# A change to a kernel

A Trainium2 kernel in raw Bass. Each change is traced through the code before it is run; then its result is given, and at the end why.

## The inputs

From the reference program:

~~~python
D_MODEL = 1024
BATCH = 1
SEQ = 256
DEPTH = 2
HEAD_DIM = 64
MIX_WIDTH = D_MODEL
GROUP_WIDTH = MIX_WIDTH // 2
N_HEADS = GROUP_WIDTH // HEAD_DIM
CONV_WIDTH = 31
MOBA_BLOCK = 256
MOBA_TOPK = 3
MOBA_Q_CHUNK = 32
NSA_KV_HEADS = 2
NSA_KV_WIDTH = NSA_KV_HEADS * HEAD_DIM
NSA_CMP_LEN = 32
NSA_CMP_STRIDE = 16
NSA_CMP_HIDDEN = 256
NSA_SEL_BLOCK = 64
NSA_TOPN = 16
NSA_WINDOW = 512
NSA_Q_CHUNK = 64
NSA_FORCE = 1e4
SWA_KV_HEADS = 2
SWA_KV_WIDTH = SWA_KV_HEADS * HEAD_DIM
SWA_WINDOW = 128
BAND_Q_BLOCK = 128
EPS = 1e-6
NEG = -1e30
TINY = 1e-30
EVEN_SIZES = (GROUP_WIDTH, GROUP_WIDTH, GROUP_WIDTH, GROUP_WIDTH, GROUP_WIDTH, GROUP_WIDTH, GROUP_WIDTH)
ODD_SIZES = (GROUP_WIDTH, NSA_KV_WIDTH, NSA_KV_WIDTH, NSA_KV_WIDTH, NSA_KV_WIDTH, NSA_KV_WIDTH,
             NSA_KV_WIDTH, 3 * N_HEADS, GROUP_WIDTH, GROUP_WIDTH, SWA_KV_WIDTH, SWA_KV_WIDTH, GROUP_WIDTH)
EVEN_IN = sum(EVEN_SIZES)
ODD_IN = sum(ODD_SIZES)
DEPTH_2 = 1
RET_HEADS = 4
RET_DK = 256
def setup_inputs(seed=0):
    out = dict(first_inputs(seed))
    for name, value in second_inputs(seed + 1).items():
        if name != "x":
            out[name + "_2"] = value
    return out
def setup_inputs(seed=0):
    import zlib
    import numpy as np
    out = dict(_drawn_inputs(seed))
    spreads = {}
    factors = {'norm_g': 4.363,
     'a_conv_b': 3.586,
     'a_ln_g': 8.0,
     'a_ln_b': 8.0,
     'b_qnorm_g': 8.0,
     'b_knorm_g': 8.0,
     'c_qnorm_g': 8.0,
     'c_knorm_cmp_g': 8.0,
     'c_knorm_slc_g': 8.0,
     'c_knorm_win_g': 8.0,
     'c_pos_k': 8.0,
     'c_pos_v': 35.793,
     'c_k_b1': 8.0,
     'c_k_b2': 37.169,
     'c_v_b1': 35.309,
     'c_v_b2': 22.521,
     'd_qnorm_g': 8.0,
     'd_knorm_g': 8.0,
     'd_sinks': 41.216,
     'norm1_g_2': 5.464,
     'ret_gn_g_2': 37.312,
     'ret_gn_b_2': 36.731,
     'norm2_g_2': 17.156,
     'norm_f_g_2': 24.008,
     'rel_bias_2': 27.355}
    for name, (base, spread) in spreads.items():
        noise = np.random.default_rng([zlib.crc32(name.encode()), seed]).standard_normal(out[name].shape)
        drawn = base * np.exp(spread * noise) if base else spread * noise
        out[name] = jnp.asarray(drawn.astype(out[name].dtype))
    for name, factor in factors.items():
        out[name] = (out[name] * factor).astype(out[name].dtype)
    return out
~~~

## The kernel

This version passes the check below. Parts that the changes do not touch are left out, as marked.

~~~python
import numpy as np
import concourse.bass as bass
from concourse import mybir
from contextlib import ExitStack
F32 = mybir.dt.float32
F32R = mybir.dt.float32r
ALU = mybir.AluOpType
ACT = mybir.ActivationFunctionType
AX = mybir.AxisListType
P = 128
S = 256
TT = S // P
D = 1024
KD = D // P
GW = 512
HD = 64
NH = 8
TAPS = 31
NCMP = 15
RH, RDK, RDV = 4, 256, 512
AG, AH = 3, 4
EPS = 1e-6
GN_EPS = 1e-5
LINE = 384
# ... lines 25 to 33 left out
ARENA = 18568
# ... lines 35 to 38 left out
OD_ONE = dict(kcvc=((512, 256),), kskw=((768, P), (1024, P)), vsvw=((896, P), (1152, P)), vdgt=((2456, P), (1280, 24)),
              kd=((2328, P),))
IN2 = dict(rq=0, rk=1024, rv=2048, rg=4096, ga=10752, gb=11776)
IN2_ATT = 6144
PAIRED = ("qc0", "qc1", "qd0", "qd1", "zc0", "zc1", "zd0", "zd1")
RET_FILL = [x.split() for x in ("aq0_0 aq0_1", "ak0_0 ak0_1", "aq1_0 aq1_1", "ak1_0", "ak1_1", "aq2_0 aq2_1", "av0", "av1", "av2")]
BEFORE_NORM = dict(x1=("kcvc", "kskw"), x2=("ak2_0", "ak2_1"), x3=("f1_0", "f1_1"))
# ... lines 46 to 53 stand in the diff
GATED = [f"rg{i}" for i in range(8)] + [f"ga{i}" for i in range(4)] + [f"gb{i}" for i in range(4)]
FILL_A = [[GATED[2 * i], "/", GATED[2 * i + 1]] for i in range(7)] + [["gb2", "/", "gb3.0", "/", "gb3.1"]]
ADA_FIRST = ("ad2a", "ad2b", "ad3a", "ad3b")
ADA_VECTOR = ("ad4a", "ad5a", "ad4b", "ad5b", "ad6a", "ad7a", "ad6b", "ad7b")
ADA_LATE = tuple(f"ad{g}{x}" for g in range(8, 12) for x in "ab")
# ... lines 59 to 76 left out
    own = lambda names: [(n, [n]) for n in names]
# ... lines 78 to 112 left out
    bank, uses, last, count = {}, {}, {}, {}
# ... lines 114 to 116 left out
        last[b], count[b] = n, uses[g] + 1
# ... lines 118 to 131 left out
    at, before, last = [], [], {}
# ... lines 133 to 165 left out
        before = RAW_BEFORE[WEIGHT_AT[u]]
# ... lines 167 to 191 left out
ONES_AT = CONV_AT + 4 * TAPS
IDENT_AT = ONES_AT + P
SINKS_AT = IDENT_AT + P
EPS_AT = SINKS_AT + NH
N_COLS = EPS_AT + 1
SMALL = dict(halves=P, kw2=4 * HD, vw2=2 * HD, vb2=2 * HD, rel=AG * AH)
# ... lines 198 to 217 left out
UNITS = attention_units()
# ... lines 219 to 224 left out
NORMS = ["x0", "bq0", "bq1", "bk0", "bk1", "x1", "kskw", "qc0", "qc1", "qd0", "cmp", "qd1", "kd", "x2", "x3", "xf"]
NORM_AT = {n: i for i, n in enumerate(NORMS)}
STREAM = {n: i for i, n in enumerate(n for n in NORMS if n[0] == "x")}
# ... lines 228 to 232 left out
def mixer_kernel(nc, a, out):
    ctx = ExitStack()
    with ctx:
        sems = {}
        def sem(name):
            if name not in sems:
                sems[name] = ctx.enter_context(nc.semaphore(name))
            return sems[name]
        def sb(name, shape, dt=F32):
            return ctx.enter_context(nc.sbuf_tensor(name, shape, dt))
        def over(name, under, at, shape):
            return nc.alloc_sbuf_tensor_at(name, shape, F32R, offset=nc.lookup_mloc(under).addr + 4 * at)
# ... lines 245 to 265 left out
        dil_bias = sb("dil_bias", [P, AG, AH, S])
# ... lines 267 to 269 left out
        rstd = sb("rstd", [P, 512])
# ... lines 271 to 275 left out
        arena = sb("arena", [P, ARENA])
        ones, ident, sinks, eps = (cols[:, at:at + n] for at, n in ((ONES_AT, P), (IDENT_AT, P), (SINKS_AT, NH), (EPS_AT, 1)))
        at = np.cumsum([0] + list(SMALL.values())).tolist()
        halves, kw2, vw2, vb2, rel = (small[:, at[i]:at[i + 1]] for i in range(len(SMALL)))
        kw2, vw2, vb2, rel = cut(kw2, 2 * HD), cut(vw2, HD), vb2[0:NCMP], rel[0:32]
# ... lines 281 to 296 left out
        stream_rstd = rstd[:, 352:356]
# ... lines 298 to 319 left out
        av = place(4096, AG, 2, GW)
        gaT, gbT = place(8192, 8, S), place(10240, 8, S)
        aqT, akT = place(12288, AG, AH * S), place(15360, AG, AH * S)
        mT = place(4096, 8, S)
# ... lines 324 to 329 stand in the diff
        yret_lo = over("yret_lo", arena, 0, [P, 16, S])
        yret_hi = over("yret_hi", arena, 12288, [P, 2, AG, AH * S])
        x_gain = dict(x1=over("x_gain_one", prob2, HALF_LINE, [P, 2, KD, S]), x2=over("x_gain_two", prob2, HALF_LINE, [P, 2, KD, XSTEP]),
                      x3=over("x_gain_three", arena, 12032 + HALF_LINE, [P, 2, KD, XSTEP]))
        att_hi = over("att_hi", arena, 7168, [P, AH, S])
        att_lo = over("att_lo", wide, 1024, [P, AH, S])
        hid_hi = over("hid_hi", arena, 0, [P, 32, S])
        hid_lo = over("hid_lo", arena, 8192, [P, 32, S])
        raw_slots = [raw[:, i] for i in range(NRAW)] + [probT[:, 0:UNIT], arena[:, LATE_AT:LATE_AT + UNIT]] + \
            [arena[:, EARLY_AT + UNIT * i:EARLY_AT + UNIT * (i + 1)] for i in range(len(EARLY))] + \
            [arena[:, at:at + UNIT] for at in (12288, 14336, 0, 2048)] + [wide[:]] + \
# ... lines 341 to 362 left out
        st = ctx.enter_context(nc.psum_tensor("sums", [P, 512], F32))
        sc = [ctx.enter_context(nc.psum_tensor(f"scores{i}", [P, 512], F32)) for i in range(2)]
# ... lines 365 to 372 left out
        first_in, setup_in = sem("first_in"), sem("setup_in")
# ... lines 374 to 430 left out
        class Steps:
            def __init__(self, eng, name):
                self.eng, self.sem, self.n = eng, sem(name), 0
            def did(self, ins):
                ins.then_inc(self.sem, 1)
                self.n += 1
# ... lines 437 to 440 left out
        def _(sp):
# ... lines 442 to 445 left out
            for u in LOADS[1:]:
# ... lines 447 to 461 left out
                elif u in ADA_VECTOR:
# ... lines 463 to 465 left out
                    elif at == 4:
                        sp.wait_ge(h_ready, KD * (STREAM["x2"] + 1))
# ... lines 468 to 500 left out
                if u == "rv0a":
# ... lines 502 to 504 left out
                    sp.dma_start(dil_bias[:].rearrange("p g h j -> p (g h) j"), skew).then_inc(sem("dil_in"), 16)
# ... lines 506 to 510 left out
        def _(pool):
# ... lines 512 to 514 left out
            def high(u):
                n, m = WEIGHT_AT[u], SPLIT_AT[u]
                pool.wait_ge(proj_ready, GROUP_AT["zc0"] + 1 if u == SHARED_HI[0] else LAST_READ[SPLIT[HI_BEFORE[m]]] + 1)
# ... lines 518 to 520 left out
            def low(u):
# ... lines 522 to 524 left out
                for i, at in enumerate(quarters(u)):
                    if u in PLACED:
                        pool.wait_ge(sem("hi_pool"), 4 * PLACED.index(u) + i + 1)
                    nc.gpsimd.tensor_tensor(lo_slots[RAW_AT[n]][:, at], raw_slots[RAW_AT[n]][:, at],
                                            hi_slots[HI_AT[m]][:, at].bitcast(F32), ALU.subtract).then_inc(lo_ready, 1)
            for u in SPLIT:
# ... lines 531 to 538 left out
                if u == "wo1_3":
                    for n in range(2):
                        pool.wait_ge(proj_ready, GROUP_AT["zd1"] + 1)
# ... lines 542 to 544 left out
                        nc.gpsimd.tensor_tensor(fl(parts[:, 1, 2 * n:2 * n + 2]), fl(yT1[:, 2 * n:2 * n + 2]), fl(parts[:, 0, 2 * n:2 * n + 2]).bitcast(F32),
                                                ALU.subtract).then_inc(sem("y_low_pool"), 1)
# ... lines 547 to 550 left out
            pool.wait_ge(sem("last_rstd"), 1)
# ... lines 552 to 554 left out
        def _(pe):
# ... lines 556 to 561 left out
            def end(last):
                last.then_inc(proj_ready, 1)
                state["filled"] += 1
# ... lines 565 to 578 left out
            def plain(name, src, wait=None, ks=range(KD), fresh=True, done=True):
# ... lines 580 to 583 left out
                todo = [(k, j) for k in ks for j in range(n)] if wait else [(k, j) for j in range(n) for k in ks]
                for i, (k, j) in enumerate(todo):
                    if wait and j == 0:
                        wait(k)
                    first = fresh and (k == ks[0] if not wait else i == 0)
                    last = nc.tensor.matmul(b[:, S * j:S * j + S], w[:, k, P * j:P * j + P], src[:, k, :], start=first,
                                            stop=done and (k == ks[-1] if not wait else i == len(todo) - 1))
                if done:
                    end(last)
            def features(name, hi, lo, chunks, wait=None):
# ... lines 594 to 599 left out
                by_k = wait is not None and name[:2] not in ("wr", "f2")
                if by_k:
                    todo.sort(key=lambda x: x[1])
                for i, (j, k, whi, wlo, u, in_unit) in enumerate(todo):
                    first = i == 0 or not by_k and todo[i - 1][0] != j
                    stop = i == len(todo) - 1 or not by_k and todo[i + 1][0] != j
                    if wait is not None and (todo[i - 1][1] != k if by_k and i else j == 0):
# ... lines 607 to 615 left out
            def project(name, fresh=None):
                wait = None if fresh is None else lambda k: pe.wait_ge(h_ready, KD * fresh + k + 1)
# ... lines 618 to 621 left out
            def two_units(names, stretches, pair=None, done=True):
                pair = pair or dict(banks=[None, None])
                for stretch in stretches:
                    ks, products, wait = stretch
# ... lines 626 to 646 left out
            every = ((0, 0), (1, 0), (0, 1))
            def convolved(lo, hi):
                return [((2 * c, 2 * c + 1), every, lambda k, n=n: pe.wait_ge(y_ready, n + 1)) for n, c in enumerate(Y_ORDER) if lo <= n < hi]
# ... lines 650 to 698 left out
            def keep_running(n):
                for _ in range(n):
                    nc.tensor.matmul(pt[:, 0:P], ident, ident, start=True, stop=True)
            def column_sums(k, first, stop):
                for t in range(TT):
                    at = S * k + P * t
# ... lines 705 to 716 stand in the diff
                state["norm"] += 1
                pe.wait_ge(norm_sq, norms_before(name) + 1)
                pe.wait_ge(norm_var, n)
                if NORMS[n - 1] in STREAM:
                    pe.wait_ge(norm_done, n)
                if name in COLUMNS:
                    for i in range(4):
# ... lines 724 to 726 left out
                        last = nc.tensor.matmul(st[:, 2 * i:2 * i + 2], sq[:, S * c + P * t:S * c + P * t + P],
                                                cut(halves[:], HD)[:, :, 0], start=True, stop=True)
                    last.then_inc(norm_sum, 1)
                else:
                    nc.tensor.matmul(st[:, 0:w], halves[:], sq[:, 0:w], start=True, stop=True).then_inc(norm_sum, 1)
# ... lines 732 to 749 left out
                    for group in key_groups("kd" if part == "d" else "kskw"):
# ... lines 751 to 816 left out
            def token_sums(done):
                nc.tensor.matmul(st[:, 0:S], ones[:], wide[:, 1024:1024 + S], start=True, stop=True).then_inc(sem(done), 1)
            def between(name):
# ... lines 820 to 829 left out
                elif name[:2] == "H:":
                    n, halves = int(name[2]), [int(name[4:])] if name[4:] else [0, 1]
                    ready = lambda k, n=n: pe.wait_ge(sem("y_low_pool"), n + 1)
                    state["pair"] = two_units(("wo1_0", "wo1_1"), [([2 * n + x for x in halves], every, ready)], state["pair"] if n else None, done=False)
# ... lines 834 to 839 left out
                elif "." in name:
                    chunk(*name.split("."))
                elif name[1] != ":":
                    project(name)
# ... lines 844 to 850 stand in the diff
                if src is not None:
                    w = whole(name)
                    for k in ks:
                        last = nc.tensor.matmul(dst, w[:, k, c:c + P], src[:, k, :], start=k == 0, stop=k == KD - 1)
                else:
                    whi, wlo = weight(name)
                    for k in ks:
# ... lines 858 to 931 left out
            state["norm"] += 1
            chunk("ug0", "0", src=x_scaled)
            stream_spread("x0")
# ... lines 935 to 946 stand in the diff
            project("bk0")
            head_sums("bq1")
            project("bk1")
# ... lines 950 to 1066 left out
            pe.wait_ge(*evacuated(last_in(2, "zc0")))
# ... lines 1068 to 1133 left out
            for name in BRANCHES:
                i = int(name[2])
                if name[1] == "r":
                    wait = (lambda k: pe.wait_ge(y_ready, 6 + k // 2 + 1)) if i == 0 else None
                    features(name, None, yret_lo, [[(f"{name}{x}", 0, 0)] for x in "ab"], wait)
# ... lines 1139 to 1152 left out
            for i in range(8):
                wait = (lambda k: pe.wait_ge(sem("hid_ready"), k // 2 + 1)) if i == 0 else None
                features(f"f2_{i}", hid_hi, hid_lo, [[(f"f2_{i}a", 0, 0), (f"f2_{i}b", 0, 16)]], wait)
                if i == KD - 1:
                    pe.wait_ge(norm_done, NORM_AT["xf"])
                    pe.wait_ge(sem("sq_total"), len(BEFORE_NORM) + 1)
                    column_sums(0, True, False)
            keep_running(2)
            pe.wait_ge(stream_sq, squares_of("xf", KD - 1))
            column_sums(KD - 1, False, True).then_inc(norm_sum, 1)
# ... lines 1163 to 1169 stand in the diff
            state = dict(hi=0)
            def passing(name, most=len(SPLIT)):
                while state["hi"] < most:
# ... lines 1173 to 1178 left out
                    old = GROUP_AT["wr0"] - 1 if v in HI_MORE else -1 if HI_BEFORE[m] is None else LAST_READ[SPLIT[HI_BEFORE[m]]]
# ... lines 1180 to 1204 left out
            def head_squares(name, dst):
# ... lines 1206 to 1212 left out
                else:
                    nc.scalar.activation(dst, b[:, 0:w], ACT.Copy).then_inc(free_of(name), 1)
            def root(name):
# ... lines 1216 to 1219 left out
                if name in STREAM:
                    act.wait_ge(norm_sum, NORM_AT[name] + 1)
                    act.wait_ge(norm_done, NORM_AT[name])
                    nc.scalar.activation(stream_rstd, st[:, 0:4], ACT.Sqrt, bias=eps, scale=1.0 / D).then_inc(norm_sqrt, 1)
# ... lines 1224 to 1234 left out
            def high_parts(name, shift):
                n = STREAM[name]
                for k in range(KD):
                    act.wait_ge(h_full, KD * (n - 1) + k + 1)
                    h = h_bank(k) if n == 1 else wide[:, S * k:S * k + S]
                    if shift is None:
                        nc.scalar.activation(parts[:, 0, k, :], h, ACT.Copy).then_inc(h_hi, 1)
# ... lines 1242 to 1258 left out
            def scale_bias(part, at, qt):
# ... lines 1260 to 1262 left out
                elif part == "d":
                    act.wait_ge(const_in, 16 * 2)
                    act.wait_ge(sc_free, [u for u in PART["c"] if UNITS[u][4:6] == (at, 0) and UNITS[u][2]][-1] + 1)
# ... lines 1266 to 1271 left out
            def transposed_out(u, rounds):
                part, step, br, last_br, at, qt, n = UNITS[u]
                m = 3 if part == "a" else 4
                for r in rounds:
# ... lines 1276 to 1284 left out
                    nc.scalar.activation(pT(u, br, r)[0:w, 0:m, :], cut(transposed(u, r)[0:w, 0:P * m], P), ACT.Copy).then_inc(pt_ready, 1)
            two = lambda t, i: fl(t[:, 2 * i:2 * i + 2])
            hi_of = lambda i: fl(parts[:, 0, 2 * i:2 * i + 2])
            def between(name):
# ... lines 1289 to 1293 left out
                elif name == "L:centre":
                    act.wait_ge(sem("ln_centred"), 1)
                    nc.scalar.activation(wide[:, 1024:2048], fl(yT0[:, 0:4]), ACT.Square).then_inc(sem("ln_sq"), 1)
                elif name == "L:var":
                    act.wait_ge(sem("ln_var"), 1)
                    nc.scalar.activation(rstd[:, 0:S], rstd[:, 0:S], ACT.Sqrt).then_inc(sem("ln_sqrt"), 1)
# ... lines 1300 to 1323 left out
            def attention(units, fill, begun=0):
                for u in units[begun:1]:
                    exps(u)
                for i, u in enumerate(units):
# ... lines 1328 to 1341 left out
                    if UNITS[u][0] == "a":
                        operand_high([(yret_piece(j), yretT[:, 2 * j:2 * j + 2], [(sem("rg_done"), j + 1), (sc_ready, PART["a"][2 * (j // AG) + 1] + 1)])
# ... lines 1344 to 1363 left out
            def operand_high(pieces):
                for i, (dst, src, wait) in enumerate(pieces):
                    for w in wait:
                        act.wait_ge(*w)
                    nc.scalar.activation(dst, src, ACT.Copy).then_inc(y_hi, 1)
# ... lines 1369 to 1374 left out
            act.dma_start(small[:], a["small"]).then_inc(setup_in, 16)
            root("x0")
            act.wait_ge(sem("silu_c_zero"), 1)
            act.wait_ge(sem("run_up"), 1)
            nc.scalar.activation(silu_c[:, :, 0], col("c_2", 0, 8), ACT.Silu).then_inc(sem("silu_c_ready"), 1)
            table(ACT.Sigmoid)
            passing("uv1", SPLIT_AT["ug1"] + 1)
# ... lines 1382 to 1387 stand in the diff
            copy_out("ug1", tmp[:, 1], fn=ACT.Sigmoid)
            table(ACT.Sqrt)
            head_squares("bq0", fl(bqT[:, 0:2]))
            head_squares("bq1", fl(bqT[:, 2:4]))
# ... lines 1392 to 1405 left out
            def output_parts(layer, stream, gain, shift):
# ... lines 1407 to 1416 left out
                for i in range(4):
# ... lines 1418 to 1430 left out
                    nc.scalar.activation(fl(xT[:, 2 * i:2 * i + 2]), bank(name)[:], ACT.Copy).then_inc(sem("x_stored"), 1)
# ... lines 1432 to 1439 left out
            nc.scalar.activation(sq[:, 0:512], arena[:, L + 2048:L + 2560], ACT.Square).then_inc(norm_sq, 1)
# ... lines 1441 to 1446 left out
            nc.scalar.activation(vs, values[:, :, 0:P], ACT.Copy).then_inc(sem("vs_ready"), 1)
            nc.scalar.activation(vw, values[:, :, P:2 * P], ACT.Copy).then_inc(free_of("vsvw"), 1)
# ... lines 1449 to 1453 left out
            nc.scalar.activation(vd, b[:, :, 0:P], ACT.Copy).then_inc(sem("vd_ready"), 1)
# ... lines 1455 to 1461 left out
            def hidden_copy(v, group):
                b = ready(group, v == 0)
                nc.scalar.activation(hid_row[:, v, :], b[:, 0:2 * P], ACT.Copy).then_inc(free_of(group), 1)
# ... lines 1465 to 1516 left out
            for h in range(RH):
# ... lines 1518 to 1523 left out
                for half in range(2):
# ... lines 1525 to 1529 left out
                    last.then_inc(free_of(f"rt{h}_{half}"), 1)
# ... lines 1531 to 1543 left out
            def gained(k):
                nc.scalar.activation(h32[:, k, :], xT[:, k, :], ACT.Copy, scale=col("norm_f_g_2", k)).then_inc(sem("x_gained"), 1)
            for i in range(16):
# ... lines 1547 to 1558 left out
                nc.scalar.activation(two(hid_hi, i), src, ACT.Square if i < 2 else ACT.Copy).then_inc(sem("hid_high"), 1)
            for i in range(8):
                passing(f"f2_{i}")
                if i == 0:
                    act.wait_ge(*evacuated("f2_0"))
                    act.wait_ge(norm_done, NORM_AT["xf"])
                    nc.scalar.activation(st[:, S:2 * S], xT[:, 0, :], ACT.Square).then_inc(stream_sq, 1)
                else:
                    stream_squares(i, i + 1, f"f2_{i}")
                if i < KD - 1:
# ... lines 1569 to 1576 stand in the diff
            act.wait_ge(sem("stored"), 64)
        @block.vector
        def _(dve):
            own = Steps(dve, "dve_step")
# ... lines 1581 to 1584 left out
            def variance(name):
# ... lines 1586 to 1588 left out
                if name in K_NORMS:
                    V.tensor_scalar(rstd_of(name), st[:, 0:8], 1.0 / HD, EPS, ALU.mult, ALU.add).then_inc(norm_var, 1)
# ... lines 1591 to 1593 left out
                if name in Q_NORMS:
                    V.tensor_scalar(rstd_of(name), st[:, 0:8], HD * EPS, None, ALU.add).then_inc(norm_var, 1)
                    return
                V.tensor_scalar(rstd[:, 0:w], st[:, 0:w], 1.0 / HD, EPS, ALU.mult, ALU.add).then_inc(norm_var, 1)
            def stream_norm(name, gain, shift=None, pair=None):
                n = STREAM[name]
                full = lambda k: h_bank(k) if n == 1 else wide[:, S * k:S * k + S]
                def low(k):
                    dve.wait_ge(h_hi, KD * (n - 1) + k + 1 + 4 * (n == 1 and k < 4))
                    h, hi = full(k), parts[:, 0, k, :].bitcast(F32)
                    if shift is None:
                        V.tensor_tensor(parts[:, 1, k, :], h, hi, ALU.subtract).then_inc(h_ready, 1)
# ... lines 1606 to 1609 left out
                V.reciprocal(stream_rstd, stream_rstd).then_inc(norm_var, 1)
                dve.wait_ge(sem("stream_spread"), n + 1)
                spread = st[:, S:2 * S]
                if name == "xf":
                    for i in range(3):
                        dve.wait_ge(sem("x_gained"), 2 * i + 2)
                        V.tensor_tensor(cut(wide[:, 512 * i:512 * i + 512], S), h32[:, 2 * i:2 * i + 2],
                                        spread.unsqueeze(1).broadcast_to([P, 2, S]), ALU.mult).then_inc(sem("scaled"), 1)
# ... lines 1618 to 1653 left out
            def keys_out(group, src, dst, gain):
                dve.wait_ge(*evacuated(src))
                b = ready(group)
                ins = V.scalar_tensor_tensor(dst, b[:, 0:dst.shape[-1]], col(gain), dst, ALU.mult, ALU.mult)
# ... lines 1658 to 1660 left out
            def score_max(u):
# ... lines 1662 to 1694 left out
                for i in range(4) if part == "b" or part == "c" and br == 0 else ():
# ... lines 1696 to 1699 left out
                    ins = V.scalar_tensor_tensor(e[:, i, 0:n], sc[f][:, S * bi:S * bi + n],
# ... lines 1701 to 1710 left out
                top = st[:, S + 12 + 4 * (u % 3):S + 12 + 4 * (u % 3) + 4]
                own.did(V.tensor_reduce(top, e[:, :, 0:n], AX.X, ALU.max, negate=True))
                own.settle()
                V.tensor_scalar(s[:, 4:8], top, 1e28, None, ALU.min).then_inc(mx_ready, 1)
            def normalise(u):
# ... lines 1716 to 1722 stand in the diff
                    own.settle()
                    own.did(V.tensor_tensor(factor, s[:, 8:12], factor, ALU.add))
                    own.settle()
                if part == "c" and br == 0:
                    own.did(V.tensor_scalar(factor, s[:, 8:8 + m], 1e-30, None, ALU.max))
                    own.settle()
                own.did(V.reciprocal(factor, factor if part == "d" or part == "c" and br == 0 else s[:, 8:8 + m]))
                own.settle()
                if part == "a":
                    V.tensor_scalar(e[:, 0:AG, 0:n], e[:, 0:AG, 0:n], factor, None, ALU.mult).then_inc(p_ready, 1)
# ... lines 1733 to 1739 left out
            def mixed_out(u):
                part, step, br, last_br, at, qt, n = UNITS[u]
                dve.wait_ge(pv_ready, step + 1)
                if part == "a":
                    hi, lo = att_hi[:, at, P * qt:P * qt + P], att_lo[:, at, P * qt:P * qt + P]
                    own.did(V.tensor_copy(hi, po[:, 0:P]))
                    own.settle()
                    V.tensor_tensor(lo, po[:, 0:P], hi.bitcast(F32), ALU.subtract).then_inc(po_free, 1)
                    return
                y, c = dict(b=(yT0, 4), c=(yT1, 0), d=(yT1, 4))[part]
                gate = dict(b="zb", c="zc", d="zd")[part] + str(at)
                dve.wait_ge(*evacuated(gate))
                y = y[:, c + 2 * at:c + 2 * at + 2, P * qt:P * qt + P]
                to = y if part == "c" else cut(sc[at][:], S)[:, :, P * qt:P * qt + P]
                V.scalar_tensor_tensor(to, cut(po[:, 0:S], P), 0.5, y, ALU.mult, ALU.mult).then_inc(po_free, 1)
# ... lines 1755 to 1769 left out
            def mod_out(name, lo, hi):
                b = cut(ready(name)[:, 0:4 * (hi - lo)], 4)
                for c in range(4):
                    rows = slice(HROW * c, HROW * c + HROW)
                    ins = V.tensor_tensor(mod[rows, lo:hi], b[rows, :, c], col("b_ada_2", lo, hi - lo)[rows], ALU.add)
# ... lines 1775 to 1779 left out
            def between(name):
                if name[:2] == "ad":
                    ada_out(name)
                elif name == "modA":
# ... lines 1784 to 1786 left out
                    V.tensor_tensor(gain1[:], st[:, S + 24:S + 32], col("norm1_g_2", 0, 8), ALU.mult).then_inc(sem("gain_ready"), 1)
                elif name[0] == "z":
                    gate_out(name)
                elif name == "kd":
                    keys_out("sp_kd", "kd", kdT, "d_knorm_g")
                elif name in ("L:mean", "sq"):
                    src = fl(y_a)
# ... lines 1794 to 1796 left out
                    else:
                        own.settle()
                    own.did(V.tensor_tensor(wide[:, 1024:1536], src[:, 0:512], src[:, 512:1024], ALU.add))
                    own.settle()
# ... lines 1801 to 1809 stand in the diff
                    V.tensor_scalar(rstd[:, 0:S], st[:, 0:S], 1.0 / GW, EPS, ALU.mult, ALU.add).then_inc(sem("ln_var"), 1)
                elif name == "L:scale":
                    dve.wait_ge(sem("ln_sqrt"), 1)
                    own.did(V.reciprocal(st[:, 0:S], rstd[:, 0:S]))
                    own.settle()
                    V.tensor_tensor(y_a, y_a, every(st[:, 0:S]), ALU.mult).then_inc(sem("ln_scaled"), 1)
# ... lines 1816 to 1823 left out
            def attention(units, fill):
                score_max(units[0])
                score_max(units[1])
                for i, u in enumerate(units):
# ... lines 1828 to 1832 left out
                    if i and UNITS[u - 1][3]:
                        mixed_out(u - 1)
                    if UNITS[u][0] == "a":
                        operand_low([(yret_lo[:, 2 * j:2 * j + 2], yretT[:, 2 * j:2 * j + 2], yret_piece(j)) for j in YRET_AFTER.get(i, ())])
                mixed_out(units[-1])
            every = lambda ap: ap.unsqueeze(1).broadcast_to([P, 4, S])
            y_a = yT0[:, 0:4]
            def narrow_attention(units, fill, ending=lambda: None):
# ... lines 1841 to 1850 stand in the diff
                        between(name)
                if UNITS[units[-2]][3]:
                    mixed_out(units[-2])
                ending()
                mixed_out(units[-1])
            def operand_low(pieces):
                for dst, src, hi in pieces:
                    state["y"] += 1
                    dve.wait_ge(y_hi, state["y"])
                    V.tensor_tensor(dst, src, hi.bitcast(F32), ALU.subtract).then_inc(y_ready, 1)
# ... lines 1861 to 1877 left out
            V.reciprocal(stream_rstd, stream_rstd).then_inc(norm_var, 1)
            dve.wait_ge(sem("stream_spread"), 1)
# ... lines 1880 to 1882 left out
            for k in range(KD):
                V.tensor_tensor(h_zero[:, k, :], x_scaled[:, k, :], st[:, S:2 * S], ALU.mult).then_inc(h_ready, 1)
            V.tensor_copy(bn[:, 0, 9:10], st[:, S:S + 1]).then_inc(norm_done, 1)
# ... lines 1886 to 1888 left out
            def padded(i):
                dve.wait_ge(*evacuated(f"uv{i}"))
                dve.wait_ge(*((sem("ug0_gate"), 1) if i == 0 else evacuated("ug1")))
                V.tensor_tensor(hpad[:, 2 * i:2 * i + 2, TAPS - 1:], cut(tmp[:, i], S), cut((sc[1], po)[i][:], S), ALU.mult) \
                    .then_inc(sem("hpad_ready"), 1)
                dve.wait_ge(sem("hpad_ready"), i + 1)
            def taps(i, lo, hi):
                for tap in range(lo, hi):
                    for c in (2 * i, 2 * i + 1):
                        y, h = (sc[0], po)[i][:, S * (c % 2):S * (c % 2) + S], hpad[:, c, tap:tap + S]
                        if tap == 0:
                            own.did(V.tensor_scalar(y, h, conv_col(c, 0), col("a_conv_b", c), ALU.mult, ALU.add))
# ... lines 1901 to 1906 stand in the diff
                b = ready(f"dl{g}")
                V.tensor_tensor(line[:, g, :], b[0:AH, 0:LINE], linemask[:, g, :], ALU.add).then_inc(free_of(f"dl{g}"), 1)
            for g in range(AG):
                dve.wait_ge(*evacuated(f"dl{g}"))
            V.tensor_copy(bn[0:AH, 1, 9:10], sc[0][0:AH, 0:1]).then_inc(sem("line_ready"), 1)
            padded(1)
            taps(0, 12, TAPS)
            for i, name in enumerate(("bq0", "bq1")):
# ... lines 1915 to 1963 left out
            def shift_low(name, shift):
                edge = x_gain[name][:, :, :, S:XW]
                dve.wait_ge(sem("gain_high"), gain_parts_of(name, -1))
                V.tensor_tensor(edge[:, 1], mod[:, shift:shift + KD].unsqueeze(2).broadcast_to([P, KD, 2]), edge[:, 0].bitcast(F32),
                                ALU.subtract).then_inc(sem("gain_parts"), 1)
            def gained_low(name, gain, i, src):
                dve.wait_ge(stream_sq, squares_of(name, 2 * i))
                for k in (2 * i, 2 * i + 1) if i else (1,):
                    ins = V.tensor_tensor(wide[:, 0:S] if k == KD - 1 else st[:, S:2 * S], wide[:, S * k:S * k + S], st[:, S:2 * S], ALU.add)
# ... lines 1973 to 1978 left out
                for j in range(2):
                    k = 2 * i + j
                    V.scalar_tensor_tensor(x_gain[name][:, 1, k, 0:S], bank(src)[:, S * j:S * j + S], gain[:, k:k + 1],
                                           x_gain[name][:, 0, k, 0:S].bitcast(F32), ALU.mult, ALU.subtract).then_inc(sem("gain_parts"), 1)
                V.tensor_copy(bn[:, 1, 9:10], bank(src)[:, 0:1]).then_inc(free_of(src), 1)
            def pair_out(name, i, dst):
                dve.wait_ge(proj_ready, GROUP_AT[BEFORE_NORM[name][i]] + 1)
                for j in range(2):
                    own.did(V.tensor_copy(pair_shift(i, j), pair_bank(i, j)[:, S:S + 1]))
                    V.tensor_tensor(dst[:, S * j:S * j + S], pair_bank(i, j)[:, 0:S], rstd[:, 0:S], ALU.mult).then_inc(sem("pair_scaled"), 1)
# ... lines 1989 to 1993 left out
            def half_rows(units, j, silu, rows, used):
                n = WEIGHT_AT[units[j]]
                dve.wait_ge(raw_in[RAW_AT[n]], raw_target(n))
                for k in range(4):
                    for i in range(2):
# ... lines 1999 to 2002 left out
                        else:
# ... lines 2004 to 2007 left out
                            ins = V.scalar_tensor_tensor(total, w, c, total, ALU.mult, ALU.add)
# ... lines 2009 to 2018 left out
            def late_half(j):
                half_rows(ADA_LATE, j, late_silu, st, sem("late_used"))
                if j % 2:
                    at = 16 * (4 + j // 2)
                    flipped_sums(st, tmp[:, 0], sem("late_flipped"), j // 2 + 1, late_table[:, at:at + 16], sem("late_table"), 5 + j // 2)
# ... lines 2024 to 2084 left out
            def summed_rows(g):
                used = 2 * (g - 4)
                for k in range(KD):
                    for i in range(2):
# ... lines 2089 to 2100 left out
                        ins = V.scalar_tensor_tensor(total, w, c, total, ALU.mult, ALU.add)
# ... lines 2102 to 2105 left out
                for i in range(2):
                    dve.wait_ge(sem("ada_used"), used + 3 + i)
                    at = 16 * (g + i - 4)
                    flipped_sums(sc[i], tmp[:, i], sem("ada_flipped"), g + i - 3, late_table[:, at:at + 16], sem("late_table"), g + i - 3)
# ... lines 2110 to 2113 left out
            for h in range(RH):
# ... lines 2115 to 2118 left out
                V.tensor_tensor(e, sc[h % 2][:, 0:LINE], decay[:, h, :], ALU.mult).then_inc(sem("ret_decayed"), 1)
# ... lines 2120 to 2166 left out
            for i in range(16):
# ... lines 2168 to 2178 left out
                V.tensor_tensor(two(hid_lo, i), square, two(hid_hi, i).bitcast(F32), ALU.subtract).then_inc(sem("hid_ready"), 1)
            for k in range(KD):
                gated(xT[:, k, :], ready(f"f2_{k}")[:, 0:S], k, 40).then_inc(free_of(f"f2_{k}"), 1)
                if 0 < k < KD - 1:
                    dve.wait_ge(stream_sq, squares_of("xf", k))
                    ins = V.tensor_tensor(wide[:, 0:S] if k == KD - 2 else st[:, S:2 * S], wide[:, S * k:S * k + S], st[:, S:2 * S], ALU.add)
# ... lines 2185 to 2190 left out
def shape_constants():
# ... lines 2192 to 2204 left out
    rel = (np.where(i < S, i, i - P)[None, :] - j).astype(f)
# ... lines 2206 to 2210 left out
    onehot = np.zeros((32, AG, LINE), f)
# ... lines 2212 to 2222 left out
def lay_out(inputs):
# ... lines 2224 to 2267 left out
        part = unit(u)
# ... lines 2269 to 2274 left out
    rel = np.zeros((P, AG * AH), np.float32)
    rel[0:32] = v["rel_bias_2"]
    kw2 = np.tile(v["c_k_w2"][0].reshape(2, P, 1, HD), (1, 1, 2, 1)).transpose(1, 0, 2, 3).reshape(P, 4 * HD)
    small = [(p[:, None] // HD == p[None, :] // HD).astype(np.float32), kw2, tiles(v["c_v_w2"][0]),
             np.broadcast_to(np.tile(v["c_v_b2"].reshape(HD), 2), (P, 2 * HD)), rel]
# ... lines 2280 to 2293 left out
~~~

## The check

Each version is built for the chip and then run in the instruction-level simulator with its race detector on. The run must end, and the outputs must be finite and agree with the reference within bounds. A version can fail by a data race, a semaphore race, a deadlock, NaN or inf, wrong values, a read of memory that it has not written, or a refusal by the build. The simulator fills memory that was never written with NaN and refuses most reads of bytes that still belong to an earlier tile.

## Change 1, to the kernel above

~~~diff
--- before.py
+++ after.py
@@ -46,8 +46,8 @@
 XW, XSTEP = S + 2, S + 16
 FILL_B = [x.split() for x in ("zb1.0 S: zb1.1 ad0 L:mean E:zb0", "za0 L:sq E:zb1 E:ad0 L:centre F:sq", "za1 E:za0 L:var", "ad1 B:wo0 L:scale")]
 FILL_CD = [x.split() for x in (
-    "N:kd F:zc0", "zc1.0 E:kd", "zc1.1", "F:zc1", "modA zd0.0.0", "zd0.0.1 E:modA", "",
-    "zd0.1", "zd1.0 E:zd0", "", "S: zd1.1.0", "zd1.1.1", "E:zd1", "H:0", "H:1.0", "H:1.1")]
+    "N:kd F:zc0", "zc1.0 E:kd", "zc1.1", "F:zc1", "modA zd0.0.04", "zd0.0.48 F:modA", "",
+    "zd0.1", "zd1.0 E:zd0", "", "zd1.1.02 S: zd1.1.24", "zd1.1.48", "F:zd1", "H:0", "H:1.0", "H:1.1")]
 SCALE_BEFORE, SCALE_BEHIND = {6: (0, 1), 12: (1, 1)}, {2: (0, 0), 7: (1, 0)}
 PLACED = ("zd0", "zd1", *(f"wo1_{i}" for i in range(4)))
 HEAD_B, HEAD_CD = ["bv1", "sp_bk1", "zb0"], ["vc2", "zc0", "sp_kd"]
@@ -324,6 +324,8 @@
         first_bias = dil_bias[:].rearrange("p g h j -> p (g h j)")[:, 2048:3072].rearrange("p (a h j) -> p a h j", a=2, h=4)
         linemask = dil_bias[0:AH].rearrange("p g h j -> p (g h j)")[:, AG * LINE:2 * AG * LINE].rearrange("p (g u) -> p g u", g=AG)
         onehot = dil_bias[0:32].rearrange("p g h j -> p (g h j)")[:, 0:AG * LINE].rearrange("p (g u) -> p g u", g=AG)
+        onehot_r = over("onehot_parts", dil_bias, 0, [P, AG, LINE])[0:32]
+        rel_hi, rel_lo = (over(f"rel_{x}", arena, 12104 + 16 * i, [P, AG * AH])[0:32] for i, x in enumerate(("high", "low")))
         ada_flip = dil_bias[:].rearrange("p g h j -> p (g h j)")[:, 2304:2816]
         ron = cut(probT[:, 0:1024], GW)
         decay = cut(probT[:, 1024:2560], LINE)
@@ -705,12 +707,12 @@
                     last = nc.tensor.matmul(st[:, 2 * t:2 * t + 2], wide[:, at:at + P], ones[:, 0:2], start=first and t == 0,
                                             stop=stop and t == TT - 1)
                 return last
-            def stream_spread(name, to=st, done=None):
+            def stream_spread(name):
                 pe.wait_ge(norm_var, NORM_AT[name] + 1)
                 for t in range(TT):
-                    last = nc.tensor.matmul(to[:, S + P * t:S + P * t + P], stream_rstd[:, 2 * t:2 * t + 1].broadcast_to([P, P]), ident,
+                    last = nc.tensor.matmul(st[:, S + P * t:S + P * t + P], stream_rstd[:, 2 * t:2 * t + 1].broadcast_to([P, P]), ident,
                                             start=True, stop=True)
-                last.then_inc(done or sem("stream_spread"), 1)
+                last.then_inc(sem("stream_spread"), 1)
             def head_sums(name):
                 n, w = NORM_AT[name], NORM_W.get(name, 512)
                 assert n == state["norm"]
@@ -844,7 +846,7 @@
             def gathered(lo, hi):
                 return [((2 * n, 2 * n + 1), every, lambda k, n=n: pe.wait_ge(y_ready, n + 3)) for n in range(lo, hi)]
             def chunk(name, j, half=None, src=None):
-                ks = range(KD) if half is None else range(4 * int(half), 4 * int(half) + 4)
+                ks = range(KD) if half is None else range(int(half[0]), int(half[1]))
                 b, c = begin(name) if j == "0" and ks[0] == 0 else bank(name), P * int(j)
                 dst = b[:, 2 * c:2 * c + S]
                 src = h_one if src is None and name not in SPLIT_AT else src
@@ -935,12 +937,13 @@
             chunk("ug0", "1", src=x_scaled)
             project("uv1", fresh=0)
             features("ug1", *h_parts, [[("ug1", P * j, 0)] for j in range(2)], lambda k: pe.wait_ge(sem("h0_low"), k + 1))
-            pe.wait_ge(setup_in, 16)
+            pe.wait_ge(sem("rel_low"), 1)
             pe.wait_ge(sem("line_const_in"), 32)
             pe.wait_ge(sem("silu_c_ready"), 1)
             for g in range(AG):
                 b = begin(f"dl{g}")
-                end(nc.tensor.matmul(b[0:AH, 0:LINE], rel[:, AH * g:AH * g + AH], onehot[:, g, :], start=True, stop=True))
+                nc.tensor.matmul(b[0:AH, 0:LINE], rel_hi[:, AH * g:AH * g + AH], onehot_r[:, g, :], start=True, stop=False)
+                end(nc.tensor.matmul(b[0:AH, 0:LINE], rel_lo[:, AH * g:AH * g + AH], onehot_r[:, g, :], start=False, stop=True))
             project("bq0")
             project("bq1")
             head_sums("bq0")
@@ -1163,7 +1166,6 @@
             state["norm"] += 1
             keep_running(2)
             stream_spread("xf")
-            stream_spread("xf", sc[0], sem("second_spread"))
             assert state["filled"] == len(BANKED) and state["norm"] == len(NORMS)
         @block.scalar
         def _(act):
@@ -1382,6 +1384,8 @@
             for k in range(KD):
                 act.wait_ge(h_ready, k + 1)
                 nc.scalar.activation(parts[:, 0, k, :], h_zero[:, k, :], ACT.Copy).then_inc(sem("h0_high"), 1)
+            act.wait_ge(setup_in, 16)
+            nc.scalar.activation(rel_hi, rel, ACT.Copy).then_inc(sem("rel_high"), 1)
             act.wait_ge(*evacuated("ug0"))
             nc.scalar.activation(tmp[:, 0], tmp[:, 0], ACT.Sigmoid).then_inc(sem("ug0_gate"), 1)
             copy_out("uv1", po[:])
@@ -1569,8 +1573,8 @@
                     gained(i)
             root("xf")
             gained(KD - 1)
-            act.wait_ge(sem("second_spread"), 1)
-            nc.scalar.activation(rstd[:, 0:S], sc[0][:, S:2 * S], ACT.Copy).then_inc(sem("last_rstd"), 1)
+            act.wait_ge(sem("stream_spread"), STREAM["xf"] + 1)
+            nc.scalar.activation(rstd[:, 0:S], st[:, S:2 * S], ACT.Copy).then_inc(sem("last_rstd"), 1)
             for i in (1, 3):
                 act.wait_ge(sem("scaled") if i == 1 else sem("scaled_pool"), 2 if i == 1 else 1)
                 act.dma_start(out[:, 512 * i:512 * i + 512], wide[:, 512 * i:512 * i + 512]).then_inc(sem("stored"), 16)
@@ -1716,7 +1720,7 @@
                 part, step, br, last_br, at, qt, n = UNITS[u]
                 e, s = prob(u), stat[:, u % 3]
                 m = 1 if part == "a" else 4
-                factor = s[:, 8:8 + m] if part in "ab" else st[:, S + 4 * (u % 3):S + 4 * (u % 3) + 4]
+                factor = s[:, 8:8 + m] if part == "a" else st[:, S + 4 * (u % 3):S + 4 * (u % 3) + 4]
                 dve.wait_ge(exp_done, u + 1)
                 if part == "d":
                     own.did(V.tensor_copy(factor, s[:, 12:16]))
@@ -1801,9 +1805,9 @@
                     V.tensor_tensor(wide[:, 1024:1024 + S], wide[:, 1024:1024 + S], wide[:, 1024 + S:1536], ALU.add).then_inc(sem("ln_folded"), 1)
                 elif name == "L:centre":
                     dve.wait_ge(sem("ln_mean"), 1)
-                    own.did(V.tensor_scalar(st[:, S:2 * S], st[:, 0:S], 1.0 / GW, None, ALU.mult))
+                    own.did(V.tensor_scalar(st[:, 0:S], st[:, 0:S], 1.0 / GW, None, ALU.mult))
                     own.settle()
-                    V.tensor_tensor(y_a, y_a, every(st[:, S:2 * S]), ALU.subtract).then_inc(sem("ln_centred"), 1)
+                    V.tensor_tensor(y_a, y_a, every(st[:, 0:S]), ALU.subtract).then_inc(sem("ln_centred"), 1)
                 elif name == "L:var":
                     dve.wait_ge(sem("ln_sum"), 1)
                     dve.wait_ge(sem("ln_centred"), 1)
@@ -1841,10 +1845,10 @@
                 for i, u in enumerate(units):
                     if i:
                         normalise(u)
+                    if i >= 2 and UNITS[units[i - 2]][3]:
+                        mixed_out(units[i - 2])
                     for name in (behind(fill[i - 1]) if i else []) + prompt(fill[i]):
                         between(name)
-                    if i >= 2 and UNITS[units[i - 2]][3]:
-                        mixed_out(units[i - 2])
                     if i + 2 < len(units):
                         score_max(units[i + 2])
                     for name in late(fill[i]):
@@ -1901,6 +1905,8 @@
                         else:
                             dve.wait_ge(own.sem, own.n - 1)
                             own.did(V.scalar_tensor_tensor(yT0[:, c, :] if tap == TAPS - 1 else y, h, conv_col(c, tap), y, ALU.mult, ALU.add))
+            dve.wait_ge(sem("rel_high"), 1)
+            V.tensor_tensor(rel_lo, rel, rel_hi.bitcast(F32), ALU.subtract).then_inc(sem("rel_low"), 1)
             padded(0)
             taps(0, 0, 12)
             for g in range(AG):
~~~

### Trace

1. The hunks, in order.
- `FILL_CD`: the pieces of `zd0.0` and `zd1.1` are renamed as k ranges, `zd1.1` is split in three, and `E:modA` and `E:zd1` become `F:`.
- New aliases: `onehot_r` over `dil_bias`, and `rel_hi` and `rel_lo` over `arena` at 12104 and 12120, all float32r.
- `stream_spread` loses `to` and `done` and always writes `st`.
- `chunk` reads `half` as two digits.
- The `dl{g}` matmul becomes two. The wait on `setup_in` becomes a wait on `rel_low`.
- The second `stream_spread("xf", sc[0], ...)` is removed.
- ScalarE writes `rel_hi` and increments `rel_high`.
- The last ScalarE copy reads `st[:, S:2 * S]` after `stream_spread`, in place of `sc[0]` after `second_spread`.
- `normalise`: the part "b" `factor` moves to `st`.
- `L:centre` scales in place in `st[:, 0:S]`.
- `narrow_attention`: `mixed_out(units[i - 2])` moves before the fill.
- VectorE writes `rel_lo` and increments `rel_low`.

2. The k ranges. `chunk(*name.split("."))` gets `half` = "04", "48" for `zd0.0`, which gives k 0..3 and 4..7 as before. For `zd1.1` it gets "02", "24", "48", which gives 0..1, 2..3 and 4..7. Every k is covered once. `begin` is called only when `j == "0" and ks[0] == 0`, that is, among these pieces, once, for `zd0.0.04`. The list still has 16 entries. The flags of the split-weight branch and the definitions of `behind`, `prompt` and `late` are left out.

3. Does the `rel` chain close? `small` is loaded with `.then_inc(setup_in, 16)`. ScalarE waits `setup_in >= 16`, writes `rel_hi` and increments `rel_high`. VectorE waits `rel_high >= 1`, writes `rel_lo` and increments `rel_low`. TensorE waits `rel_low >= 1`. The removed `pe.wait_ge(setup_in, 16)` is implied by this chain.
 Is there a cycle? ScalarE reaches the copy after `h_ready` 1..8, which VectorE increments before its new wait. The TensorE wait stands after `project("uv1")` and `features("ug1")`, so `padded(0)`, which waits on `evacuated("uv0")`, does not depend on it. The chain is acyclic in the printed lines.

4. Placement and operands. `rel_hi` covers arena words 12104..12115 and `rel_lo` covers 12120..12131, at 4-byte-aligned offsets, on 32 partitions. Both are written before their first read, by step 3. They lie in the span of `gbT` (10240..12287), a much later use. `EARLY_AT` and `HALF_LINE` are left out, so an overlap with an early raw slot cannot be decided.
 `onehot_r` names the bytes 0..1151 of `dil_bias` that `onehot` names. The load into them is left out, and the matmul still waits `line_const_in >= 32`. No printed line writes these bytes under the name `onehot_parts`. How the build treats a float32r operand filled under a float32 name, the Trainium skill does not say. This stays an open risk of refusal.
 The two matmuls use `start=True` and then `start=False` on `b[0:AH, 0:LINE]`. That is 384 columns, within one bank and one accumulation group.

5. Part "b" `factor` and `L:centre`. `factor` is `st[:, 256 + 4 * (u % 3):...]`, columns 256..267. `top` uses columns 268..279. The old `L:centre` wrote columns 256..511 and would have overwritten `factor`; the new one stays in 0..255.
 The TensorE `token_sums` that produces `ln_sum` overwrites columns 0..255. Its input `wide[:, 1024:1280]` comes from the "sq" fold of the ScalarE squares, which wait on `ln_centred`. `ln_centred` is incremented by the subtract that reads `st[:, 0:S]`. The waits that join these pieces are left out, but the data chain orders them.
 The reciprocal into `st` shares a bank with the `token_sums` matmuls. Their ordering lines are left out, so a conflict here is possible but not shown.

6. The moved `mixed_out`. It waits on `pv_ready` and on `evacuated(gate)`. Does it now precede the step that evacuates its gate? `zd0` is emptied by `E:zd0` at entry 8 and `zd1` by `F:zd1` at entry 12. Which units are "d" units depends on `UNITS`, which is left out. A deadlock cannot be shown from the printed lines.

7. The end of the kernel, TensorE side. `STREAM` numbers x0, x1, x2, x3, xf as 0..4. `stream_spread("xf")` writes `st[:, 256:384]` and `st[:, 384:512]`, and its last matmul brings `stream_spread` to 5. `st` is `[P, 512]` float32, 2048 bytes per partition, which is exactly one bank on all four quadrants.

8. VectorE side. In `stream_norm`, `dve.wait_ge(sem("stream_spread"), n + 1)` waits for 5. It then runs three `tensor_tensor` instructions that read `spread = st[:, S:2 * S]`.
 - i = 0 waits `x_gained >= 2`, i = 1 waits for 4, and i = 2 waits for 6.
 - ScalarE has issued `gained(0)` to `gained(6)` in the `f2` loop, before `root("xf")`, so these waits do not hold VectorE back for long.
 - Each instruction increments `scaled`.

9. ScalarE side. After `gained(KD - 1)`, it runs `act.wait_ge(sem("stream_spread"), STREAM["xf"] + 1)`, which is also 5. It then runs `activation(rstd[:, 0:S], st[:, S:2 * S], ACT.Copy)`. The read is ordered after the TensorE write, so the data dependency holds.
 Is it ordered against the VectorE reads? The lines from `root("xf")` to the copy are printed without a gap. The first wait on `scaled` comes after the copy, in the store loop. The printed VectorE loop waits only on `stream_spread` and `x_gained`. In the printed lines `last_rstd` is awaited only by `pool.wait_ge(sem("last_rstd"), 1)`. Both engines are released by the same increment and read the same bank and quadrants at once.

10. Is read against read harmless? The Trainium skill, "PSUM — Partial Sum Buffer", states that two engines on one bank and quadrant at the same time raise a collision, a ScalarE read against a VectorE read included, and that colliding reads return wrong data. The removed second spread put the ScalarE copy's source in `sc[0]`, another bank, behind its own semaphore. With it gone, two unordered engines access the bank of `st`.

11. The write to `rstd[:, 0:256]` does not touch `stream_rstd` at 352..355, so the copy's output raises nothing further.

12. Weighing. The unordered ScalarE and VectorE reads of `st` follow from printed lines, and no semaphore separates them on any schedule. A refusal of `onehot_r` would come earlier, but it rests on unknown behaviour of the builder. The possible conflicts of steps 4 to 6 rest on lines left out. The forecast is a PSUM bank conflict at the final norm, reported as a data race.

Verdict before the run: it fails with a data race (chance of passing: 22 in 100).

### Result

The version read memory that it had not written, or went out of bounds.

~~~text
RuntimeError: Attempt to read data for sbuf tensor onehot_parts_51 (id: 34) accessed memory that's potentially conflicting with
  - dil_bias (line 242, 
~~~

## Trying a fix

The message names a read of `onehot_parts` (id 34) on bytes that conflict with `dil_bias`, whose position begins "line 242"; the rest is cut. The change made the `dl{g}` matmuls read `onehot_r`, words 0 to 1151 of `dil_bias` (`AG * LINE` = 3 * 384), but no printed instruction writes `onehot_parts`. The constants are likely still loaded as `dil_bias`. Step 4 left this open. `rel_hi` and `rel_lo` do have writers under their own names. The repair chosen here writes `onehot_r` after `line_const_in` reaches 32 and before TensorE reads it. A VectorE copy from `onehot` supplies that, also as float32r. Behind `taps(0, 0, 12)` it adds no cycle: VectorE waits for the `dl` matmuls next, and they already need that load.

~~~diff
--- before.py
+++ after.py
@@ -938,5 +938,5 @@
             project("uv1", fresh=0)
             features("ug1", *h_parts, [[("ug1", P * j, 0)] for j in range(2)], lambda k: pe.wait_ge(sem("h0_low"), k + 1))
-            pe.wait_ge(sem("rel_low"), 1)
+            pe.wait_ge(sem("rel_low"), 2)
             pe.wait_ge(sem("line_const_in"), 32)
             pe.wait_ge(sem("silu_c_ready"), 1)
@@ -1910,4 +1910,6 @@
             padded(0)
             taps(0, 0, 12)
+            dve.wait_ge(sem("line_const_in"), 32)
+            V.tensor_copy(onehot_r, onehot).then_inc(sem("rel_low"), 1)
             for g in range(AG):
                 b = ready(f"dl{g}")
~~~

The copy gives every byte of `onehot_r` a writer of that name, and `rel_low` at 2 orders it before both matmuls without another semaphore. The values 0 and 1 survive rounding. New risks are the exact overlap of source and destination under two names, and a left-out wait that meets the later `dl` matmuls. The unordered reads of `st` at the end and the placement of `rel_hi` may still fail. Passing is somewhat likelier than not. Chance of passing: 66 in 100.

The patched version failed with a data race.

~~~text
PsumBankConflict: PSUM bank conflict (core 0): PE WRITE(sums) and the earlier DVE WRITE(sums) both use PSUM bank 3, partitions 0-31, and nothing orders them: the earlier instruction is DVE instruction #189 and engine PE is only synchronized with DVE instructions through #188. Two engines may not access one 2048-byte PSUM bank within the same 32-partition quadrant at the same time, reads included and whether or not their bytes overlap (here partitions 0-127 on DVE and 0-127 on PE): the bank is one single-ported RAM per partition and the hardware does not arbitrate. On trn2 the NEFF runs to completion and NRT reports TRAINIUM_NC_ERROR_TYPE_PSUM_COLLISION (NRT_EXEC_COMPLETED_WITH_ERR, code 1004), a colliding read can return corrupted data and a colliding Activation or DVE write is mostly dropped; measured for every pairing of a PE write, an Activation read or write and a DVE read or write in one block, clean across quadrants and across banks. Order the two with a semaphore wait, or put them on different banks. (neuron-cc's scheduler fences such pairs, in a pass concourse does not run; T
~~~

### A second try, on top of the first

The first fault is gone: the read of `onehot_parts` no longer fails, and a fault it hid shows. PE writes `sums`, which is `st`, in bank 3; the earlier DVE write is #189, and PE is synchronized only through #188. The message is cut. Change 1 moved part "b" `factor` into `st`, so each `normalise` there writes that bank by its `reciprocal` once `exp_done` allows it. The `token_sums` matmuls of the `L:` pieces also fall in part b. Likely #188 is the `ln_folded` add and #189 the next `reciprocal`. The columns differ, the bank does not. The repair moves `factor` back to `stat`, outside PSUM. Step 9 shows the same slip in the last ScalarE copy and VectorE reads of `st`; a wait on `last_rstd` orders them.

~~~diff
--- before.py
+++ after.py
@@ -1616,4 +1616,5 @@
                 spread = st[:, S:2 * S]
                 if name == "xf":
+                    dve.wait_ge(sem("last_rstd"), 1)
                     for i in range(3):
                         dve.wait_ge(sem("x_gained"), 2 * i + 2)
@@ -1721,5 +1722,5 @@
                 e, s = prob(u), stat[:, u % 3]
                 m = 1 if part == "a" else 4
-                factor = s[:, 8:8 + m] if part == "a" else st[:, S + 4 * (u % 3):S + 4 * (u % 3) + 4]
+                factor = s[:, 8:8 + m] if part in "ab" else st[:, S + 4 * (u % 3):S + 4 * (u % 3) + 4]
                 dve.wait_ge(exp_done, u + 1)
                 if part == "d":
~~~

Part b's `reciprocal` leaves the bank, as in the passing kernel, while `L:centre` keeps its in-place form. At the end VectorE reads `st` only after the ScalarE copy, which needs nothing from those reads, so no cycle arises. The main risk is the moved `mixed_out`: `po_free` now comes before the fill work, so a PE write that leaned on it could be unordered. The identity of #189 is inferred too. Chance of passing: 66 in 100.

The patched version passed the check.

The last run confirms that both patches together pass; the version was not run on a chip. The copy into `onehot_r` ends the refusal of the first run, but it likely only quiets the check: it writes the same values to the same bytes under another name. No run tested alone the `factor` hunk or the `last_rstd` wait, nor showed that #188 and #189 are the guessed instructions. The `last_rstd` wait adds no order between a VectorE write and a TensorE write, so the `factor` hunk is what bears on the reported pair. The waits before the `token_sums` matmuls are left out, so which TensorE write was reported is a guess too. Given up are `factor` in `st`, the overlap of the last ScalarE copy with the VectorE reads of `st`, and a start of the `dl` matmuls before VectorE has issued taps 0 to 11.

## Why change 1 failed

The first rule comes from the check's description and the message: most reads of bytes that still belong to another tensor are refused, this one among them. `over` calls `nc.alloc_sbuf_tensor_at`, which makes a second tensor at the address, not a view. Before the change the matmul read `onehot`, a slice of `dil_bias` itself.

Likely only the checker objects to that read: the address is the same and `pe.wait_ge(sem("line_const_in"), 32)` stays.

The second rule is that of the PSUM bank: two engines that use one bank and quadrant need an order, even at different columns. Before the change part b kept `factor` in `s`, a slice of `stat`. That the write of `factor` was the one reported is likely, since it is the DVE write to `st` that the change adds in part b.

The same rule covers the reads at the final norm. Before the change the last ScalarE copy read `sc[0]`, a different bank from that of `st`.

The trace in hindsight. Step 4 found the fact, "No printed line writes these bytes under the name `onehot_parts`", but filed it as an open risk about float32r. It did not ask whether the simulator lets one tensor read what another wrote. The diff introduces the name, so no left-out line can write it. Step 4 also says "bytes 0..1151"; these are words, 4608 bytes.

Step 12 called this "unknown behaviour of the builder". The build accepted the kernel, and the `dl{g}` matmuls run long before the final norm, so this read ranks first.

Step 5 compared the columns of `factor`, `top` and `L:centre`, all VectorE writes, but against the TensorE writes to `st` the bank decides. It looked for a conflict at the reciprocal into `st` and left it as "possible but not shown". It should have ranked that risk above the final norm: nothing printed orders the `normalise` that follows the `L:mean` fold against the `token_sums` matmul that produces `ln_mean`, and they come earlier.

The conflict of steps 9 and 10 was never reached: two runs stopped before it, and the patched version orders those reads.

To carry over. When a change adds a tensor with `alloc_sbuf_tensor_at` over another tensor's bytes, find the instruction that writes it under the new name before its first read. If there is none, the simulator refuses most such reads, so rank the risk by where the read stands in the program. When a change moves a scratch value into PSUM, check the other engines' accesses to the whole bank in the same quadrants, not only to the same columns.
